# A change to a kernel

A Trainium2 kernel in Tile. Each change is traced through the code before it is run; then its result is given, and at the end why.

## The inputs

From the reference program:

~~~python
D_MODEL = 1024
BATCH = 1
SEQ = 512
DEPTH = 2
DEC_BATCH = 8
DEC_SEQ = 1
PAST_LEN = 4096
PAGE_SIZE = 128
N_EVEN = (DEPTH + 1) // 2
N_ODD = DEPTH // 2
CONV_W = 4
CHUNK = 64
EPS = 1e-6
GDN_HEADS = 8
GDN_DK = 128
GDN_DV = 128
GDN_KW = GDN_HEADS * GDN_DK
GDN_VW = GDN_HEADS * GDN_DV
GDN_CONV_DIM = 2 * GDN_KW + GDN_VW
GLA_HEADS = 4
GLA_DK = D_MODEL // 2 // GLA_HEADS
GLA_DV = D_MODEL // GLA_HEADS
GLA_KW = GLA_HEADS * GLA_DK
GLA_VW = GLA_HEADS * GLA_DV
GLA_RANK = 16
GLA_TAU = 16.0
SSD_DI = 2 * D_MODEL
SSD_P = 64
SSD_HEADS = SSD_DI // SSD_P
SSD_N = 128
SSD_G = 4
SSD_CONV_DIM = SSD_DI + 2 * SSD_G * SSD_N
EVEN_SPLITS = (GDN_KW, GDN_KW, GDN_VW, GDN_VW, GDN_HEADS, GDN_HEADS, GLA_KW, GLA_KW, GLA_VW, GLA_VW, GLA_RANK)
EVEN_IN = sum(EVEN_SPLITS)
EVEN_OUT = GDN_VW + GLA_VW
ODD_SPLITS = (SSD_DI, SSD_CONV_DIM, SSD_HEADS)
ODD_IN = sum(ODD_SPLITS)
kernel_name = 'hybrid_gdn_gla_ssd_decode_step'
_first_inputs = setup_inputs
~~~

The reference program's inputs, by name, type and shape:

~~~text
x_prompt: float32 [1, 512, 1024]
x_sample: float32 [8, 1, 1024]
state_gdn_conv: float32 [1, 8, 3, 3072]
state_gdn: float32 [1, 8, 8, 128, 128]
state_gla: float32 [1, 8, 4, 128, 256]
state_ssd_conv: float32 [1, 8, 3, 3072]
state_ssd: float32 [1, 8, 32, 64, 128]
e_pre_g: float32 [1, 1024]
e_post_g: float32 [1, 1024]
e_w_in: float32 [1, 1024, 7200]
e_conv_w: float32 [1, 4, 3072]
e_conv_b: float32 [1, 3072]
gdn_a_log: float32 [1, 8]
gdn_dt_bias: float32 [1, 8]
gdn_norm_g: float32 [1, 128]
gla_w_lr: float32 [1, 16, 512]
gla_b_lr: float32 [1, 512]
gla_norm_g: float32 [1, 256]
e_w_out: float32 [1, 2048, 1024]
o_pre_g: float32 [1, 1024]
o_post_g: float32 [1, 1024]
o_w_in: float32 [1, 1024, 5152]
ssd_conv_w: float32 [1, 4, 3072]
ssd_conv_b: float32 [1, 3072]
ssd_dt_bias: float32 [1, 32]
ssd_a_log: float32 [1, 32]
ssd_d: float32 [1, 32]
ssd_norm_g: float32 [1, 2048]
o_w_out: float32 [1, 2048, 1024]
~~~

## The kernel

This version passes the check below. Parts that the changes do not touch are left out, as marked.

~~~python
from contextlib import ExitStack
import concourse.bass as bass
import concourse.tile as tile
from concourse import mybir
from concourse._compat import with_exitstack
from concourse.masks import make_identity
F32 = mybir.dt.float32
F32R = mybir.dt.float32r
BF16 = mybir.dt.bfloat16
U8 = mybir.dt.uint8
AF = mybir.ActivationFunctionType
ALU = mybir.AluOpType
MULT, ADD, SUB, MIN, MAX, POW = ALU.mult, ALU.add, ALU.subtract, ALU.min, ALU.max, ALU.pow
P = 128
D = 1024
NK = D // P
TP = 512
NS = 8
T = TP + NS
HALF = (slice(0, 256), slice(256, T))
GROUPS = ((0, 1), (2, 3, 4))
C = 128
NC = TP // C
EPS = 1e-6
GH = 8
LH = 4
SH = 32
SG = 4
E_K, E_V, E_GG, E_B, E_A = 1024, 2048, 3072, 4096, 4104
E_LQ, E_LK, E_LV, E_LG, E_LR = 4112, 4624, 5136, 6160, 7184
O_X, O_B, O_C, O_DT = 2048, 4096, 4608, 5120
DKS = float(128 ** -0.5)
POOL_SPLIT = ((0, 8), (5, 8), (3, 8), (0, 8))
NXR = 2
PSET = ()
HEADN = 2
HEADT = ("dec", 2)
BG = 5
WARM = 17
AT = (2, 4, 6, 6, 7)
WEN = "dp"
STAGE = ("st", 4)
FINE = 0
SLOW = (3, 4)
SQD = ((0, 0), (1, 0), (2, 0), (3, 0))
SHARE = ((0, 0),(1,0), (2, 0), (3, 0), (4, 0)), ((0, 0), (2, 0))
LAST = (5, {7: ("dec", 2), 6: ("st",), 5: ("mix",)}), (4, {7: ("dec", 2), 6: ("st",)})
ALIAS = {}
# ... lines 49 to 93 left out
):
# ... lines 95 to 97 left out
    cst = ctx.enter_context(tc.tile_pool(name="cst", bufs=1))
    wrk = ctx.enter_context(tc.tile_pool(name="wrk", bufs=1))
    drm = ctx.enter_context(tc.tile_pool(name="drm", bufs=1, space=bass.MemoryType.DRAM))
    psm = ctx.enter_context(tc.tile_pool(name="psm", bufs=1, space=bass.MemoryType.PSUM))
    BUFS = {
# ... lines 103 to 105 left out
    npo = [0]
    phase = [0]
    PBUFS = {"pj": 2, "po": 1, "pf": 1, "pr": 2, "px": 1, "ps": 1}
    uid = [0]
    def sb(shape, dt=F32, tag="f1"):
        uid[0] += 1
        return wrk.tile(shape, dt, name=f"{tag}_{uid[0]}", tag=tag, bufs=BUFS[tag])
    def const(shape, name, dt=F32):
        return cst.tile(shape, dt, name=name)
    def bank(tag):
        uid[0] += 1
        if tag == "ps" and phase[0] == 2:
            tag = "pr"
        if tag == "pc":
            tag = "ps"
        if tag == "po":
            tag = ("po", "pf")[npo[0] % 2 if phase[0] < 2 else 0]
            npo[0] += 1
        return psm.tile([P, 512], F32, name=f"{tag}_{uid[0]}", tag=tag, bufs=PBUFS[tag])
    def scratch(shape, name):
        return drm.tile(shape, F32, name=name)
    def c4(ap):
        return ap.rearrange("p (c t) -> p c t", c=NC)
    def bc3(ap, n):
        return ap.unsqueeze(2).to_broadcast([ap.shape[0], ap.shape[1], n])
    def tt(eng, out, a, b, op):
        eng.tensor_tensor(out, a, b, op=op)
    def stt(out, a, s, b, op0, op1):
        dve.scalar_tensor_tensor(out, a, s, b, op0=op0, op1=op1)
    def chunk(c):
        return slice(c * C, (c + 1) * C)
    def chunk_sums(out, src):
        for c in range(NC):
            dve.tensor_tensor_scan(out[:, chunk(c)], ones[0:src.shape[0], :], src[:, chunk(c)], 0.0, op0=MULT, op1=ADD)
    def load_rows(main, extra, tags, between=None):
        rows = []
        for i in range(NC + 1):
            if i == 2 and between:
                between()
            src = main[i * P:(i + 1) * P, :] if i < NC else extra
            rows.append([])
            for q in range(2):
                xt = sb([P, TP], tag=tags[2 * i + q])[0:src.shape[0], :]
                dma(xt, src[:, q * TP:(q + 1) * TP])
                rows[i].append(xt)
        return rows
    def load_w(w, row0, col0):
        raw = sb([P, NK, P], tag="raw")
        dma(raw, w[row0:row0 + D, col0:col0 + P].rearrange("(k p) c -> p k c", p=P))
        return raw
    def xblock(rows, i, k):
        return rows[i][k // 4][:, (k % 4) * P:(k % 4 + 1) * P]
# ... lines 158 to 172 left out
    def early():
        dma(grow, e_pre_g[0].rearrange("(t f) -> t f", f=P))
        first.append(load_w(e_w_in[0], 0, E_K))
    xrow = load_rows(x_prompt[0], x_sample[:, 0, :], ["kq"] * 8 + ["ap"] * 2, early)
    wsm = sb([P, NK, P], tag="raw")
# ... lines 178 to 197 left out
    def load_wk(w, ks, col0):
        raw = sb([P, NK, P], tag="raw")
        for h in range(2):
            src = w[ks[4 * h] * P:(ks[4 * h] + 4) * P, col0:col0 + P]
            dma(raw[:, 4 * h:4 * h + 4], src.rearrange("(k p) c -> p k c", p=P))
        return raw
# ... lines 204 to 208 left out
    PJ = ["pj", "pj"]
    def split_w(raw, tag="w", parts=1, fine=None):
        out = []
        for r in range(parts):
# ... lines 213 to 221 left out
            act.activation(wh, rv, AF.Copy)
            n_, m_ = POOL_SPLIT[3 if phase[0] == 0 and bg else phase[0]]
            m_ = m_ * n // NK if (nsplit[0] % 10 in PSET if PSET and phase[0] == 2 else n_ and nsplit[0] % n_ == n_ - 1) else 0
            for eng, k in ((dve, slice(0, n - m_)), (pool, slice(n - m_, n))):
                if k.start < k.stop:
# ... lines 227 to 230 left out
    def project_half(wts, rhs, b):
        ps = bank(PJ[npj[0] % len(PJ)])[:, 0:HALF[b].stop - HALF[b].start]
        npj[0] += 1
        for k in range(NK):
            uh, ul = rhs[k]
            wh, wl = wts[k]
            pe.matmul(ps, wh, uh[b], start=(k == 0), stop=False)
            pe.matmul(ps, wh, ul[b], start=False, stop=False)
            i0 = pe.matmul(ps, wl, uh[b], start=False, stop=(k == NK - 1))
        lastmm[:] = [i0.ins]
        return ps
    def project(wts, rhs):
        return [project_half(wts, rhs, b) for b in range(2)]
    def split_tile(tag):
        if tag == "u":
            return sb([P, 256], F32R, tag="ua"), sb([P, T - 256], F32R, tag="ub")
        t = sb([P, T], F32R, tag=tag)
        return t[:, HALF[0]], t[:, HALF[1]]
    def tick():
        for _ in range(BG):
            if bg and next(bg[0], None) is None:
                bg.pop(0)
    def drain():
        while bg:
            if next(bg[0], None) is None:
                bg.pop(0)
    later = []
    def run_later():
        for s in later:
            s[0] -= 1
        for s in [s for s in later if s[0] <= 0]:
            later.remove(s)
            with tc.issue_after(lastmm[0]):
                s[1]()
    def proj(w, col0, rhs, row0=0):
        tick()
        r = project(split_w(load_w(w, row0, col0)), rhs)
        run_later()
        return r
    def hsl(ap, b):
        return ap[:, HALF[b]]
    def rsqrt_cols(out, ssum, scale, eps):
        pool.tensor_scalar(out, ssum, scale, eps, op0=MULT, op1=ADD)
        return pool.tensor_tensor(out, out, nhalf[0:out.shape[0], 0:out.shape[1]], op=POW)
    def norm_turn(rows, out, gain, tags, shared=False):
# ... lines 276 to 278 left out
        def scales(c):
            n = P if c < NC else NS
            for q in range(2):
                if shared and q == 0:
                    junk = sb([P, TP], BF16, tag="dec")
                    dve.scalar_tensor_tensor(junk[0:n, :], rows[c][q], 1.0 / D, rows[c][q], op0=MULT, op1=MULT, accum_out=ss[0:n, c, q:q + 1])
                elif (c, q) in SQD:
                    dve.scalar_tensor_tensor(out[c][q], rows[c][q], 1.0 / D, rows[c][q], op0=MULT, op1=MULT, accum_out=ss[0:n, c, q:q + 1])
                else:
                    junk = sb([P, TP], BF16, tag="jk")
                    act.activation(junk[0:n, :], rows[c][q], AF.Square, scale=1.0 / 32.0, accum_out=ss[0:n, c, q:q + 1])
            if shared and c in SLOW:
                tt(pool, rs[0:n, c:c + 1], ss[0:n, c, 0:1], ss[0:n, c, 1:2], ADD)
                pool.tensor_scalar(rs[0:n, c:c + 1], rs[0:n, c:c + 1], 1.0, EPS, op0=MULT, op1=ADD)
            else:
                stt(rs[0:n, c:c + 1], ss[0:n, c, 0:1], EPS, ss[0:n, c, 1:2], ADD, ADD)
            norms.append(pool.tensor_tensor(rs[0:n, c:c + 1], rs[0:n, c:c + 1], nhalf[0:n, 0:1], op=POW))
        def half(b, between={}):
            for c in GROUPS[b]:
                if not (shared and b):
                    scales(c)
            for q in range(2):
                for c in GROUPS[b]:
                    dve.tensor_scalar(out[c][q], rows[c][q], rs[0:rows[c][q].shape[0], c:c + 1], None, op0=MULT)
            for k in range(NK):
                ps = bank(("po", "pr")[k % 2 if shared else b])
                for i, c in enumerate(GROUPS[b]):
                    n = P if c < NC else NS
                    pe.transpose(ps[:, i * P:i * P + n], xblock(out, c, k), ident[0:n, 0:n])
                pv = ps[:, 0:HALF[b].stop - HALF[b].start]
                uh, ul = u[k]
                i1 = act.activation(uh[b], pv, AF.Copy, scale=gain(k))
                i2 = dve.scalar_tensor_tensor(ul[b], pv, gain(k), uh[b].bitcast(F32), op0=MULT, op1=SUB)
                for f in between.get(k, ()):
                    with tc.issue_after(i1.ins), tc.issue_after(i2.ins):
                        f()
        return u, half, scales
    u0, half, scales = norm_turn(xrow, xrow, lambda k: gpre[:, k:k + 1], ["u"] * NK, True)
    wts = [split_w(first[0], fine=(dve, pool))]
    between = {k: [] for k in range(NK)}
    for k, f in zip(AT, (lambda: wts.append(split_w(wsm, fine=WE)), lambda: scales(2), lambda: scales(3), lambda: scales(4), lambda: half(1))):
        between[k].append(f)
    WE = {"pp": (pool, pool), "dp": (dve, pool), "dd": (dve, dve), "pd": (pool, dve)}[WEN]
    half(0, between)
    xrs = [const([P, 3 + T], f"xr{i}") for i in range(NXR)]
    for xr in xrs:
        pool.memset(xr[:, 0:3], 0.0)
    xri = [0]
    sm = sb([P, T], tag="smt")
    for b in range(2):
        for i, dst in ((0, xrs[0][:, 3:3 + T]), (1, sm)):
            ph = project_half(wts[i], u0, b)
            i1 = act.activation(hsl(dst, b), ph, AF.Copy)
    start = ExitStack()
    start.enter_context(tc.issue_after(lastmm[0]))
    start.enter_context(tc.issue_after(i1.ins))
    vps = bank("pr")
    for j, n in ((2, nv), (0, 120), (1, 120)):
        pe.transpose(vps[:, j * P:j * P + n], vrow[j][0:n, :], ident[0:n, 0:n])
    vcol = const([P, nv], "vcol")
    act.activation(vcol, vps[:, 2 * P:2 * P + nv], AF.Copy)
    vhalf = const([P, nv], "vhalf")
    act.activation(vhalf, vps[:, 2 * P:2 * P + nv], AF.Copy, scale=0.5)
    cvw = [const([P, 120], f"cvw{j}") for j in range(2)]
    for j in range(2):
        act.activation(cvw[j], vps[:, j * P:j * P + 120], AF.Copy, scale=0.5)
    start.close()
    def vec(nm, i=0, half=False):
        t = vhalf if half else vcol
        return t[:, voff[nm] + i:voff[nm] + i + 1]
    last1 = const([P, P], "last1")
    pool.memset(last1, 0.0)
    pool.affine_select(last1, last1, pattern=[[0, P]], compare_op=ALU.not_equal, fill=1.0,
                       base=-(P - 1), channel_multiplier=1)
    tri1 = const([P, P], "tri1")
    pool.memset(tri1, 1.0)
    pool.affine_select(tri1, tri1, pattern=[[1, P]], compare_op=ALU.is_ge, fill=0.0,
                       base=0, channel_multiplier=-1)
    tri = tri1.unsqueeze(1).to_broadcast([P, NC, P])
    tri8 = const([P, P], "tri8", U8)
    with tc.issue_after(norms[-1].ins):
        pool.tensor_copy(tri8, tri1)
    gsc = const([P, 4], "gsc")
    pool.memset(gsc, 0.0)
    dma(gsc[32:40, 0:1], gdn_dt_bias.rearrange("o h -> h o"))
    dma(gsc[32:40, 1:2], gdn_a_log.rearrange("o h -> h o"))
    dma(gsc[0:32, 2:3], ssd_dt_bias.rearrange("o h -> h o"))
    dma(gsc[0:32, 3:4], ssd_a_log.rearrange("o h -> h o"))
    drow = const([P, SH], "drow")
    dma(drow, ssd_d.to_broadcast([P, SH]))
    dcol = const([P, 16], "dcol")
    for hh in range(2):
        pool.tensor_copy(dcol[hh * 64:(hh + 1) * 64, :], drow[hh * 64:(hh + 1) * 64, hh:SH:2])
    def conv_history(state, cw, name):
        hp = sb([P, 24, NS], tag="hp")
        for g in range(3):
            rows = sb([24, D], tag="st")
            dma(rows, state[0, :, :, g * D:(g + 1) * D].rearrange("b i f -> (b i) f"))
            ps = bank("ps")
            for t in range(8):
                pe.transpose(ps[:, t * 24:(t + 1) * 24], rows[:, t * P:(t + 1) * P], ident[0:24, 0:24])
            pv = ps[:, 0:192].rearrange("p (t b i) -> p t b i", t=8, b=NS)
            dst = hp[:, g * 8:(g + 1) * 8, :]
            tmp = sb([P, 8, NS], tag="sms")
            for i in range(3):
                w = bc3(cw[:, i * 24 + g * 8:i * 24 + (g + 1) * 8], NS)
                if i == 0:
                    tt(dve, dst, pv[:, :, :, 0], w, MULT)
                else:
                    tt(dve, tmp, pv[:, :, :, i], w, MULT)
                    tt(dve, dst, dst, tmp, ADD)
        tt(pool, hp, hp, bc3(cw[:, 96:120], NS), ADD)
        return hp
    def conv(halves, j, cw, hp, tail, dst):
        xr = xrs[xri[0] % NXR]
        xri[0] += 1
        a = bank("pf") if phase[0] == 2 else sb([P, TP], tag="f1")
        for b in range(2) if halves else ():
            act.activation(hsl(xr[:, 3:3 + T], b), halves[b], AF.Copy)
        act.activation(a, xr[:, 3:3 + TP], AF.Identity, scale=cw[:, 72 + j:73 + j], bias=cw[:, 96 + j:97 + j])
        act.activation(tail[:, :, j], halves[1][:, 253:264] if halves else xr[:, TP:TP + 11], AF.Copy)
        for i in range(3):
            stt(a, xr[:, i:i + TP], cw[:, i * 24 + j:i * 24 + j + 1], a, MULT, ADD)
        th = sb([P, TP], tag="f1")
        act.activation(th, a, AF.Tanh)
        stt(dst[:, 0:TP], th, 1.0, a, ADD, MULT)
    def conv_samples(tail, cw, hp, j0, n, step, dst):
        js = slice(j0, j0 + step * (n - 1) + 1, step)
        a = sb([P, n, NS], tag="sms")
        tt(pool, a, tail[:, 3:11, js].rearrange("p b j -> p j b"), bc3(cw[:, 72:96][:, js], NS), MULT)
        tt(pool, a, a, hp[:, js, :], ADD)
        th = sb([P, n, NS], tag="sms")
        act.activation(th, a, AF.Tanh)
        tt(pool, th, th, a, MULT)
        tt(pool, dst, th, a, ADD)
    def conv_states(tail, hist, out_p, out_s):
        dma(out_s[0, :, 0:2, :], hist[0, :, 1:3, :])
        for c0, n in ((0, 3), (3, 4), (7, 4)):
            ps = bank("ps")
            pe.transpose(ps[0:n * 24, 0:P], tail[:, c0:c0 + n].rearrange("p c t -> p (c t)"), ident)
            rows = sb([n * 24, P], tag="row")
            act.activation(rows, ps[0:n * 24, 0:P], AF.Copy)
            if c0 == 0:
                dma(out_p[0, 0].rearrange("c (t f) -> (c t) f", f=P), rows)
            else:
                for c in range(n):
                    dma(out_s[0, c0 - 3 + c, 2, :].rearrange("(t f) -> t f", f=P), rows[c * 24:(c + 1) * 24, :])
    def gate(halves, g=None):
        g = g or sb([P, T], tag="vg")
        th = sb([P, T], tag="f1")
        for b in range(2) if halves else ():
            act.activation(hsl(g, b), halves[b], AF.Copy)
        act.activation(th, g, AF.Tanh, scale=0.5)
        stt(g, th, 1.0, g, ADD, MULT)
        return g
    def conv_gate(w, cols, rhs, j, cw, hp, tail, dst, last):
        if not last:
            conv(proj(w, cols[0], rhs), j, cw, hp, tail, dst)
            return gate(proj(w, cols[1], rhs))
        tick()
        wts = [split_w(load_w(w, 0, c)) for c in cols]
        into = xrs[xri[0] % NXR][:, 3:3 + T], sb([P, T], tag="vg")
        for b in range(2):
            for i in range(2):
                ph = project_half(wts[i], rhs, b)
                act.activation(hsl(into[i], b), ph, AF.Copy)
        conv(None, j, cw, hp, tail, dst)
        return gate(None, into[1])
    def log_sigmoid(z_, tag):
        e_ = sb([P, T], tag=tag)
        w_ = sb([P, T], tag=tag)
        stt(e_, z_, -1.0, z_, MULT, MIN)
        act.activation(e_, e_, AF.Exp)
        dve.tensor_scalar(w_, e_, 1.0, None, op0=ADD)
        stt(e_, w_, -1.0, e_, ADD, SUB)
        act.activation(w_, w_, AF.Ln)
        tt(pool, w_, w_, e_, SUB)
        stt(z_, z_, 0.0, w_, MIN, SUB)
    wlr = sb([P, TP], tag="c2")
    pool.memset(wlr, 0.0)
    dma(wlr[64:80, :], gla_w_lr[0])
    zg = sb([P, T], tag="dec")
    dve.tensor_scalar(zg, sm, gsc[:, 0:1], -1.0, op0=ADD, op1=MULT)
    log_sigmoid(zg, "dec")
    ea = const([P, 1], "ea")
    with tc.issue_after(i1.ins):
        act.activation(ea, gsc[:, 1:2], AF.Exp)
    dve.tensor_scalar(zg, zg, ea, None, op0=MULT)
    smg = sb([P, T], tag="ch")
    act.activation(smg, sm, AF.Copy)
    chunk_sums(smg[32:40, 0:TP], zg[32:40, 0:TP])
    gdr = scratch([GH, TP], "gdr")
    dma(gdr, smg[32:40, 0:TP])
    sdr = scratch([2, GH, NS], "sdr")
    dma(sdr[0], sm[0:8, TP:T])
    dma(sdr[1], zg[32:40, TP:T])
    sbc = sb([P, 2, GH, NS], tag="c5")
    dma(sbc, sdr.unsqueeze(0).to_broadcast([P, 2, GH, NS]))
    ps = bank("pr")
    for c in range(NC):
        pe.transpose(ps[:, chunk(c)], smg[:, chunk(c)], ident)
    gcol = const([P, NC, GH], "gcol")
    beta = const([P, NC, GH], "beta")
    act.activation(gcol, c4(ps)[:, :, 32:40], AF.Copy)
    act.activation(beta, c4(ps)[:, :, 0:8], AF.Exp, scale=-1.0)
    dve.tensor_scalar(beta, beta, 1.0, None, op0=ADD)
    dve.reciprocal(beta, beta)
    ps = bank("pr")
    pe.matmul(ps[:, 0:32], last1, gcol.rearrange("p c h -> p (c h)"), start=True, stop=True)
    glast = const([P, NC, GH], "glast")
    kdc = const([P, NC, GH], "kdc")
    neg = const([P, NC, GH], "neg")
    pv = ps[:, 0:32].rearrange("p (c h) -> p c h", c=NC)
    act.activation(glast, pv, AF.Exp)
    tt(dve, kdc, pv, gcol, SUB)
    act.activation(kdc, kdc, AF.Exp)
    act.activation(neg, gcol, AF.Exp)
    dve.tensor_scalar(neg, neg, -1.0, None, op0=MULT)
    sbeta = const([P, GH, NS], "sbeta")
    seg = const([P, GH, NS], "seg")
    act.activation(sbeta, sbc[:, 0], AF.Exp, scale=-1.0)
    dve.tensor_scalar(sbeta, sbeta, 1.0, None, op0=ADD)
    dve.reciprocal(sbeta, sbeta)
    act.activation(seg, sbc[:, 1], AF.Exp)
    with tc.issue_after(lastmm[0]), tc.issue_after(i1.ins):
        hpe = conv_history(state_gdn_conv, cvw[0], "hpe")
    taile = sb([P, 11, 24], tag="tail")
    odr = scratch([16, P, TP], "odr")
    kept = {}
    osm = sb([P, 16, NS], tag="c5")
    ccol = const([P, NC, GH], "ccol")
    sqk = const([P, NC, GH], "sqk")
    oeps = const([P, NC, GH], "oeps")
    skq = sb([P, GH, NS, 2], tag="c5")
    svg = sb([P, 2, GH, NS], tag="c5")
    udr = scratch([GH, NC, 4, 32, 32], "udr")
    mdr = scratch([GH, NC, 4, 32, 32], "mdr")
    kq, am, eg = {}, {}, {}
    def gdn_matrices(h):
        rb = sb([P, TP], tag="pre")
        dma(rb, gdr[h:h + 1, :].to_broadcast([P, TP]))
        dm = sb([P, NC, C], tag="pre")
        tt(pool, dm, bc3(gcol[:, :, h], C), c4(rb), SUB)
        act.activation(dm, dm, AF.Relu)
        act.activation(dm, dm, AF.Exp, scale=-1.0)
        pool.affine_select(dm, dm, pattern=[[0, NC], [1, C]], compare_op=ALU.is_ge, fill=0.0,
                           base=0, channel_multiplier=-1)
        act.activation(rb, rb, AF.Exp)
        k_, q_ = kq[h]
        qsq = sb([P, TP], tag="pre")
        act.activation(qsq, q_[:, 0:TP], AF.Square)
        pq = bank("px")
        for c in range(NC):
            pe.matmul(pq[:, c:c + 1], qsq[:, chunk(c)], ones[:, 0:1], start=True, stop=True)
        dve.tensor_scalar(oeps[:, :, h], pq[:, 0:NC], EPS * P, EPS * EPS * P, op0=MULT, op1=ADD)
        um = sb([P, NC, C], tag="ap")
        pm = sb([P, NC, C], tag="ap")
        ssk = sb([P, NC], tag="smp")
        rec = sb([P, NC], tag="smp")
        junk = sb([P, C], BF16, tag="jd")
        pk = bank("pr")
        for c in range(NC):
            pe.matmul(pk[:, chunk(c)], k_[:, chunk(c)], k_[:, chunk(c)], start=True, stop=True)
        for c in range(NC):
            dve.scalar_tensor_tensor(junk, pk[:, chunk(c)], 1.0, ident, op0=MULT, op1=MULT, accum_out=ssk[:, c:c + 1])
# ... lines 544 to 552 left out
        for c in range(NC):
            pe.matmul(pk[:, chunk(c)], k_[:, chunk(c)], q_[:, chunk(c)], start=True, stop=True)
        tt(dve, pm, c4(pk), dm, MULT)
        tt(dve, q_[:, 0:TP], q_[:, 0:TP], rb, MULT)
        am[h] = um, pm
    def gdn_qk(h):
        kq[h] = sb([P, T], tag="kq"), sb([P, T], tag="kq")
        for m, col in ((0, E_K), (1, 0)):
            conv(proj(e_w_in[0], col + h * P, u0) if h + m else None, (8 if m == 0 else 0) + h, cvw[0], hpe, taile, kq[h][m])
        gdn_matrices(h)
# ... lines 563 to 578 left out
    def gdn_inverse(h):
# ... lines 580 to 594 left out
        for a, b in tops:
            act.activation(y[b, :, left], ps[b, :, left], AF.Copy, scale=-1.0)
        ps = bank("px")[:, 0:256].rearrange("p (c t) -> p c t", c=NC)
        for c in range(NC):
# ... lines 599 to 610 left out
        y = sb([P, NC, 64], tag="inv")
        act.activation(y[hi], ps[hi], AF.Copy, scale=-1.0)
        ps = bank("px")[:, 0:256].rearrange("p (c t) -> p c t", c=NC)
        for c in range(NC):
# ... lines 615 to 618 left out
    def gdn_chain(heads):
# ... lines 620 to 633 left out
        for c in range(NC):
# ... lines 635 to 641 left out
            for i, (h, vT, g) in enumerate(heads):
                pu = bank("pr")
                pe.matmul(pu[:, 0:C], am[h][0][:, c, :], vss[i][:, c, :], start=True, stop=True)
                us.append(sb([P, C], tag="u1"))
                act.activation(us[i], pu[:, 0:C], AF.Copy, scale=ccol[:, c, h:h + 1])
            for i, (h, vT, g) in enumerate(heads):
                pd = bank("pr")
# ... lines 649 to 670 left out
                pe.transpose(pt[:, chunk(c)], on[:, c, :], ident)
            of = sb([P, T], tag="of")
            stt(of[:, 0:TP], pt, vec("gdng", 0, True), g[:, 0:TP], MULT, MULT)
            if h < 6:
                dma(odr[h], of[:, 0:TP])
            else:
                kept[h] = of
    def gdn_samples(h0):
        hs = slice(h0, h0 + 4)
        n = 4 * NS
        kv, qv = skq[:, hs, :, 0], skq[:, hs, :, 1]
        for j0, dst in ((8, kv), (0, qv), (16, svg[:, 0, hs])):
            conv_samples(taile, cvw[0], hpe, j0 + h0, 4, 1, dst)
        sq = sb([P, 3, 4, NS], tag="sms")
        tt(pool, sq[:, 0], kv, kv, MULT)
        tt(pool, sq[:, 1], qv, qv, MULT)
        tt(pool, sq[:, 2], kv, qv, MULT)
        ps = bank("ps")
        pe.matmul(ps[:, 0:3 * n], ones, sq.rearrange("p a h b -> p (a h b)"), start=True, stop=True)
        rk = sb([P, 3, 4, NS], tag="sms")
        act.activation(rk.rearrange("p a h b -> p (a h b)"), ps[:, 0:3 * n], AF.Copy)
        r_k = rk[:, 0].rearrange("p h b -> p (h b)")
        rsqrt_cols(r_k, r_k, 1.0, EPS)
        dve.tensor_scalar(rk[:, 1], rk[:, 1], EPS * P, EPS * EPS * P, op0=MULT, op1=ADD)
        tt(dve, rk[:, 2], rk[:, 2], rk[:, 0], MULT)
        kn = sb([P, 4, NS], tag="sms")
        tt(dve, kn, kv, rk[:, 0], MULT)
        er = sb([P, 4, NS], tag="sms")
        tt(dve, er, seg[:, hs], rk[:, 0], MULT)
        oo = sb([P, 4, NS], tag="sms")
        kqw = skq[:, hs].rearrange("p h b m -> p (h b m)")
        for h in range(h0, h0 + 4):
            j = h - h0
            w0 = min(16 * j, 32)
            st = sb([P, NS, C], tag="st")
            dma(st, state_gdn[0, :, h].rearrange("b d e -> d b e"))
            ps = bank("ps")
            for b in range(NS):
                r = slice(b % 4 * 32, b % 4 * 32 + 32)
                pe.matmul(ps[r, b // 4 * C:b // 4 * C + C], kqw[:, w0:w0 + 32], st[:, b, :], start=True, stop=True)
            rows = sb([P, 256], tag="row")
            act.activation(rows, ps[:, 0:256], AF.Copy)
            ps = bank("ps")
            for r in range(2):
                pe.transpose(ps[:, r * P:(r + 1) * P], rows[:, r * P:(r + 1) * P], ident)
            pv = ps[:, 16 * j - w0:16 * j - w0 + 272].rearrange("p (b x) -> p b x", x=34)[:, :, 0:2]
            eb = seg[:, h, :]
            uu = sb([P, NS], tag="sms")
            tt(dve, uu, pv[:, :, 0], er[:, j], MULT)
            tt(dve, uu, svg[:, 0, h], uu, SUB)
            tt(dve, uu, uu, sbeta[:, h, :], MULT)
            t2 = sb([P, NS], tag="sms")
            tt(dve, oo[:, j], pv[:, :, 1], eb, MULT)
            tt(pool, t2, rk[:, 2, j], uu, MULT)
            tt(pool, oo[:, j], oo[:, j], t2, ADD)
            ps = bank("ps")
            pe.transpose(ps[0:NS, 0:P], uu, ident)
            ur = sb([NS, 256], tag="row")
            act.activation(ur[:, 0:P], ps[0:NS, 0:P], AF.Copy)
            ud = scratch([NS, P], f"ud{h}")
            dma(ud, ur[:, 0:P])
            ubc = sb([P, NS, C], tag="sb")
            dma(ubc, ud.unsqueeze(0).to_broadcast([P, NS, C]))
            tt(pool, st, st, bc3(eb, C), MULT)
            tt(dve, ubc, ubc, bc3(kn[:, j], C), MULT)
            tt(dve, st, st, ubc, ADD)
            dma(gdn_s[0, :, h].rearrange("b d e -> d b e"), st)
        tt(pool, sq[:, 0], oo, oo, MULT)
        ps = bank("ps")
        pe.matmul(ps[:, 0:n], ones, sq[:, 0].rearrange("p h b -> p (h b)"), start=True, stop=True)
        rr = sb([P, n], tag="sms")
        stt(rr, ps[:, 0:n], 1.0 / 128.0, rk[:, 1].rearrange("p h b -> p (h b)"), MULT, ADD)
        tt(pool, rr, rr, nhalf[:, 0:n], POW)
        tt(pool, oo, oo, rr.rearrange("p (h b) -> p h b", h=4), MULT)
        stt(osm[:, hs], oo, vec("gdng", 0, True), svg[:, 1, hs], MULT, MULT)
    def gla_decay(h):
        la = sb([P, T], tag="dec")
        for b in range(2):
            ps = bank("px")
            pv = ps[:, 0:HALF[b].stop - HALF[b].start]
            pe.matmul(pv, wlr[:, h * P:(h + 1) * P], hsl(sm, b), start=True, stop=True)
            act.activation(hsl(la, b), pv, AF.Identity, bias=vec("glab", h))
        log_sigmoid(la, "dec")
        dve.tensor_scalar(la, la, 1.0 / 16.0, None, op0=MULT)
        b_ = sb([P, TP], tag="dec")
        chunk_sums(b_, la[:, 0:TP])
        mid = c4(b_)[:, :, 63:64]
        e1 = sb([P, T], tag="dec")
        e2 = sb([P, T], tag="dec")
        tt(dve, c4(e2[:, 0:TP]), c4(b_), mid.to_broadcast([P, NC, C]), SUB)
        act.activation(e1[:, 0:TP], e2[:, 0:TP], AF.Exp)
        act.activation(e2[:, 0:TP], e2[:, 0:TP], AF.Exp, scale=-1.0)
        pool.memset(e1[:, TP:T], 1.0)
        pool.memset(e2[:, TP:T], 1.0)
        em = sb([P, NC], tag="smc")
        al = sb([P, NC], tag="smc")
        el = sb([P, NC], tag="smc")
        act.activation(em, c4(b_)[:, :, 63], AF.Exp)
        act.activation(al, c4(b_)[:, :, 127], AF.Exp)
        pool.tensor_copy(el, c4(e1[:, 0:TP])[:, :, 127])
        las = sb([P, NS], tag="smc")
        act.activation(las, la[:, TP:T], AF.Exp)
        return e1, e2, em, al, el, las
    def gla_head(h, dec):
        e1, e2, em, al, el, las = dec
        sg = sb([P, 6, NS], tag="sg")
        vtok = []
        for s in range(2):
            v_ = sb([P, T], tag="vg")
            hv = proj(e_w_in[0], E_LV + h * 256 + s * P, u0)
            for b in range(2):
                act.activation(hsl(v_, b), hv[b], AF.Copy)
            pool.tensor_copy(sg[:, 2 + s], v_[:, TP:T])
            ps = bank("pr")
            for c in range(NC):
                pe.transpose(ps[:, chunk(c)], v_[:, chunk(c)], ident)
            vk = sb([P, NC, C], tag="ch")
            act.activation(vk, c4(ps), AF.Copy)
            vtok.append(vk)
        q_ = sb([P, T], tag="kqg")
        k_ = sb([P, T], tag="kqg")
        hv = proj(e_w_in[0], E_LQ + h * P, u0)
        for b in range(2):
            act.activation(hsl(q_, b), hv[b], AF.Copy, scale=DKS)
        tt(dve, q_, q_, e1, MULT)
        hv = proj(e_w_in[0], E_LK + h * P, u0)
        for b in range(2):
            act.activation(hsl(k_, b), hv[b], AF.Copy)
        tt(dve, k_, k_, e2, MULT)
        pool.tensor_copy(sg[:, 0], q_[:, TP:T])
        pool.tensor_copy(sg[:, 1], k_[:, TP:T])
        ps = bank("pr")
        for c in range(NC):
            pe.transpose(ps[:, chunk(c)], k_[:, chunk(c)], ident)
        kt = sb([P, NC, C], tag="ch")
        act.activation(kt, c4(ps), AF.Copy)
        ps = bank("pr")
        for c in range(NC):
            pe.matmul(ps[:, chunk(c)], k_[:, chunk(c)], q_[:, chunk(c)], start=True, stop=True)
        pm = sb([P, NC, C], tag="ch")
        pool.memset(pm, 0.0)
        dve.copy_predicated(pm, tri8.unsqueeze(1).to_broadcast([P, NC, P]), c4(ps))
        so = sb([P, NC], tag="smc")
        s_ = None
        pos = []
        for c in range(NC):
            cs = chunk(c)
            if c % 2 == 0:
                pos.append(bank("po"))
            po = pos[-1][:, (c % 2) * 256:(c % 2) * 256 + 256]
            if c:
                sp = sb([P, 256], tag="sp")
                act.activation(sp, s_, AF.Copy, scale=em[:, c:c + 1])
            pd = bank("pr")
            for s in range(2):
                es = slice(s * P, (s + 1) * P)
                pe.matmul(pd[:, es], kt[:, c, :], vtok[s][:, c, :], start=True, stop=True)
            sn = sb([P, 256], tag="s2")
            act.activation(sn, pd[:, 0:256], AF.Copy, scale=el[:, c:c + 1])
            if c:
                stt(sn, s_, al[:, c:c + 1], sn, MULT, ADD)
            for s in range(2):
                es = slice(s * P, (s + 1) * P)
                pe.matmul(po[:, es], pm[:, c, :], vtok[s][:, c, :], start=True, stop=(c == 0))
                if c:
                    pe.matmul(po[:, es], q_[:, cs], sp[:, es], start=False, stop=True)
            s_ = sn
            for k in range(2) if c % 2 else ():
                junk = sb([P, 256], BF16, tag="jk")
                act.activation(junk, pos[-1][:, k * 256:k * 256 + 256], AF.Square, accum_out=so[:, c - 1 + k:c + k])
        dma(gla_p[0, 0, h], s_)
        r = sb([P, NC], tag="smc")
        rsqrt_cols(r, so, 1.0 / 256.0, EPS)
        on = [sb([P, NC, C], tag="ch") for _ in range(2)]
        for g in range(2):
            for s in range(2):
                tt(dve, on[s][:, 2 * g:2 * g + 2, :], pos[g].rearrange("p (c s e) -> p c s e", c=2, s=2)[:, :, s, :],
                   bc3(r[:, 2 * g:2 * g + 2], C), MULT)
        def turn_out(s, g):
            pt = bank("pr")
            for c in range(NC):
                pe.transpose(pt[:, chunk(c)], on[s][:, c, :], ident)
            of = sb([P, T], tag="of")[:, 0:TP]
            stt(of, pt, vec("glag", s, True), g[:, 0:TP], MULT, MULT)
            dma(odr[8 + 2 * h + s], of)
        for s in range(2):
            g = gate(proj(e_w_in[0], E_LG + h * 256 + s * P, u0))
            pool.tensor_copy(sg[:, 4 + s], g[:, TP:T])
            later.append([1, lambda s=s, g=g: turn_out(s, g)])
        ps = bank("ps")
        for s in range(2):
            pe.transpose(ps[0:NS, s * P:(s + 1) * P], sg[:, 2 + s], ident)
        vr = sb([NS, 256], tag="row")
        act.activation(vr, ps[0:NS, 0:256], AF.Copy)
        vd = scratch([NS, 256], f"vd{h}")
        dma(vd, vr)
        qs = sb([P, 2, NS], tag="sms")
        tt(pool, qs[:, 0], sg[:, 0], las, MULT)
        tt(pool, qs[:, 1], sg[:, 0], sg[:, 1], MULT)
        ps = bank("ps")
        pe.matmul(ps[:, 0:NS], ones, qs[:, 1], start=True, stop=True)
        qk = sb([P, NS], tag="sms")
        act.activation(qk, ps[:, 0:NS], AF.Copy)
        pq = bank("ps")
        for hb in range(2):
            b0 = hb * 4
            st = sb([P, 4, 256], tag="st")
            dma(st, state_gla[0, b0:b0 + 4, h].rearrange("b d e -> d b e"))
            for b in range(4):
                pe.matmul(pq[b * 32:b * 32 + 32, hb * 256:hb * 256 + 256],
                          qs[:, 0, b0 + b:b0 + b + 1].to_broadcast([P, 32]), st[:, b, :], start=True, stop=True)
            vb = sb([P, 4, 256], tag="sb")
            dma(vb, vd[b0:b0 + 4].unsqueeze(0).to_broadcast([P, 4, 256]))
            for b in range(4):
                act.activation(st[:, b, :], st[:, b, :], AF.Copy, scale=las[:, b0 + b:b0 + b + 1])
                stt(st[:, b, :], vb[:, b, :], sg[:, 1, b0 + b:b0 + b + 1], st[:, b, :], MULT, ADD)
            dma(gla_s[0, b0:b0 + 4, h].rearrange("b d e -> d b e"), st)
        os_ = sb([P, 2, NS], tag="smh")
        rows = sb([P, TP], tag="sb")
        act.activation(rows, pq, AF.Copy)
        pq = bank("ps")
        for r in range(4):
            pe.transpose(pq[:, r * P:(r + 1) * P], rows[:, r * P:(r + 1) * P], ident)
        act.activation(os_.rearrange("p s (r b) -> p r s b", r=2), pq.rearrange("p (r s b x) -> p r s b x", r=2, s=2, x=32)[:, :, :, :, 0], AF.Copy)
        qv = sb([P, 2, NS], tag="sms")
        tt(pool, qv, sg[:, 2:4], qk.unsqueeze(1).to_broadcast([P, 2, NS]), MULT)
        tt(pool, os_, os_, qv, ADD)
        later.append([3, lambda: gla_sample_norm(h, os_, sg)])
    def gla_sample_norm(h, os_, sg):
        sq = sb([P, 2, NS], tag="sms")
        tt(pool, sq, os_, os_, MULT)
        ps = bank("ps")
        for s in range(2):
            pe.matmul(ps[:, 0:NS], ones, sq[:, s, :], start=(s == 0), stop=(s == 1))
        rr = sb([P, NS], tag="sms")
        dve.tensor_scalar(rr, ps[:, 0:NS], 1.0 / 256.0, EPS, op0=MULT, op1=ADD)
        tt(pool, rr, rr, nhalf[:, 0:NS], POW)
        tt(pool, os_, os_, rr.unsqueeze(1).to_broadcast([P, 2, NS]), MULT)
        tt(pool, os_, os_, sg[:, 4:6], MULT)
        tt(pool, osm[:, 8 + 2 * h:10 + 2 * h], os_, bc3(vhalf[:, voff["glag"]:voff["glag"] + 2], NS), MULT)
    def gdn_pair(h0):
        heads = []
        for h in (h0, h0 + 1):
            vT = sb([P, T], tag="vg")
            g = conv_gate(e_w_in[0], (E_V + h * P, E_GG + h * P), u0, 16 + h, cvw[0], hpe, taile, vT, h == GH - 1)
            pool.tensor_copy(svg[:, 1, h], g[:, TP:T])
            heads.append((h, vT, g))
        gdn_chain(heads)
    def gdn_front(w):
        for h in range(4 * w, 4 * w + 4):
            if h == 4 * w + 2:
                dec = gla_decay(2 * w)
            gdn_qk(h)
        bg.append(gdn_blocks(4 * w))
        gla_head(2 * w, dec)
        drain()
# ... lines 927 to 943 left out
    def load_rhs(dr, smp, ks, tags, stage, m):
        rhs = [(split_tile(tags[j][0]), split_tile(tags[j][1])) for j in range(NK)]
        for b in range(2):
            n = HALF[b].stop - HALF[b].start
            for j in range(0, NK, m):
                k = ks[j]
                if k in kept:
                    for i in range(m) if b else ():
                        pool.tensor_copy(kept[k + i][:, TP:T], smp[:, k + i, :])
                    xs = [hsl(kept[k + i], b) for i in range(m)]
                else:
                    x_ = sb([P, m, 256 + NS], tag=stage)
# ... lines 956 to 959 left out
                for i in range(m):
                    uh, ul = rhs[j + i]
                    i1 = act.activation(uh[b], xs[i], AF.Copy)
                    i2 = (pool if i % 2 else dve).tensor_tensor(ul[b], xs[i], uh[b].bitcast(F32), op=SUB)
        lastsp[:] = [i1.ins, i2.ins]
        for k in ks:
            kept.pop(k, None)
        return rhs
    def out_project(w, dr, smp, ks, gname, rtags, ptags, mid, side, add, ltags, share, last, done):
# ... lines 969 to 984 left out
        def column_sums(ps, at, src, b):
            for c in GROUPS[b]:
                n = P if c < NC else NS
                pe.matmul(ps[0:n, at + c:at + c + 1], src[:, c * P:c * P + n], ones[:, 0:1], start=True, stop=True)
        def parts_of(b):
            return ((P, slice(2 * b, 2 * b + 2)), (NS, slice(NC, NC + 1)))[0:1 + b]
        for i, b in [(i, b) for i in range(NK - late) for b in range(2)] + [(i, b) for b in range(2) for i in range(NK - late, NK)]:
            if b == 0:
                wts[i] = split_w(load_wk(w, ks[1], i * P), *lates.get(i, ()))
            if b == 0 or i >= NK - late:
                sqs[i] = sb([P, T], tag="f1") if i else acc
                ogs[i] = sb([P, T], tag="ch")
            if i % 4 == 0:
                for c in GROUPS[b]:
                    obs[c] = bank(("po", "po", "pr", "pr", "ps")[c])
            hv = project_half(wts[i], rhs, b)
            if i == 1 and b == 1:
                with tc.issue_after(lastmm[0]), tc.issue_after(lastsp[0]):
                    side()
            o = part[i][b]
            tt(dve, o, o, hv, ADD)
            act.activation(hsl(sqs[i], b), o, AF.Square)
            act.activation(hsl(ogs[i], b), o, AF.Copy, scale=vec(gname, i))
            for c in GROUPS[b]:
                n = P if c < NC else NS
                pe.transpose(obs[c][0:n, (i % 4) * P:(i % 4 + 1) * P], ogs[i][:, c * P:c * P + n], ident)
            if 0 < i < NK - late and b == 1:
                tt(pool, acc, acc, sqs[i], ADD)
            elif NK - late <= i < NK - 1:
                tt(pool, hsl(acc, b), hsl(acc, b), hsl(sqs[i], b), ADD)
            if i == 3:
                for c in GROUPS[b]:
# ... lines 1017 to 1025 left out
            if i == NK - 1:
# ... lines 1027 to 1031 left out
                for q in range(2):
                    for c in GROUPS[b]:
                        n = P if c < NC else NS
                        if (c, q) in share:
                            act.activation(low[c], low[c], AF.Copy, scale=rs[0:n, c:c + 1])
                            tt(pool, rows[c][0], low[c], rows[c][0], ADD)
                        else:
# ... lines 1039 to 1041 left out
    def next_layer(b, rows, low):
        for c in GROUPS[b]:
            n = P if c < NC else NS
            nrm[c][0] = low[c]
            for q in range(2):
                dma(hdr[c * P:c * P + n, q * TP:(q + 1) * TP], rows[c][q])
        turn(b, rows)
    RT = ["pre"] * 3 + ["inv"] * 4 + ["of"] * 3
    nrm = [[None, None] for c in range(NC + 1)]
    turns = []
    def turn(b, rows):
        if not turns:
            for c in range(NC + 1):
                n = P if c < NC else NS
                nrm[c][1] = sb([P, TP], tag="ap")[0:n, :]
            turns.append(norm_turn(rows, nrm, lambda k: vec("opre", k), ["u"] * (NK - 1) + ["smt"]))
        turns[0][1](b)
    def after_gdn():
        gdn_samples(4)
    phase[0] = 1
    out_project(e_w_out[0], odr, osm, ((0, 1, 2, 3, 8, 9, 10, 11), (12, 13, 14, 15, 4, 5, 6, 7)), "epost",
                ([("u", "u")] * NK, [("kq", "ap")] * 4 + [("vg", "vg")] * 4), ["kq"] * 4 + ["ap"] * 4,
# ... lines 1064 to 1066 left out
    PJ.append("px")
    phase[0] = 2
    hpo = hpo[0]
    nsplit[0] = HEADN
    wsm1 = sb([P, NK, P], tag="raw")
# ... lines 1072 to 1076 left out
    for b in range(2):
        for i in range(3):
            ph = project_half(wts[i], u1, b)
            if i == 0:
                dve.tensor_scalar(hsl(z2, b), ph, gsc[:, 2:3], -1.0, op0=ADD, op1=MULT)
            else:
                act.activation(hsl(xrs[(xri[0] + i - 1) % NXR][:, 3:3 + T], b), ph, AF.Copy)
    log_sigmoid(z2, "pre")
    sd = sb([P, T], tag="ch")
    ea1 = const([P, 1], "ea1")
    with tc.issue_after(i1.ins):
        act.activation(ea1, gsc[:, 3:4], AF.Exp)
    pool.memset(sd, 0.0)
# ... lines 1090 to 1123 left out
    def sample_norm(g):
# ... lines 1125 to 1129 left out
        sr = sb([P, 2, NS], tag="sms")
        dve.reduce_sum(sr, sq.rearrange("p g j b -> p g b j"), axis=mybir.AxisListType.X)
        ps = bank("ps")
        pe.matmul(ps[:, 0:16], ones, sr.rearrange("p g b -> p (g b)"), start=True, stop=True)
# ... lines 1134 to 1140 left out
    def ssd_group(g):
# ... lines 1142 to 1176 left out
        def sample_x(p):
            gs = slice(4 * g + 2 * p, 4 * g + 2 * p + 2)
            xs = sb([P, 2, NS], tag="sms")
            conv_samples(tailo, cvw[1], hpo, gs.start, 2, 1, xs)
            xd_ = xds[:, 2 * p:2 * p + 2]
            tt(pool, xd_, xs, sc2[:, 0, gs], MULT)
            tt(pool, xs, xs, bc3(dcol[:, gs], NS), MULT)
            xb = sb([P, 2, NS], tag="sms")
            tt(pool, xb, xd_, bcv.unsqueeze(1).to_broadcast([P, 2, NS]), MULT)
            tt(pool, ysm[:, gs], xs, xb, ADD)
        def sample_state(j):
# ... lines 1188 to 1191 left out
            for q in range(2):
                tt(pool, tmp[:, 4 * q:4 * q + 4], bcb[1][q], st[:, 4 * q:4 * q + 4], MULT)
            dve.reduce_sum(ysr[:, j], tmp, axis=mybir.AxisListType.X)
            tmp = sb([P, NS, P], tag="sb")
            for q in range(2):
                tt(pool, tmp[:, 4 * q:4 * q + 4], bcb[0][q], bc3(xds[:, j, 4 * q:4 * q + 4], P), MULT)
            for b in range(NS):
                act.activation(st[:, b], st[:, b], AF.Copy, scale=sc2[:, 1, pr, b:b + 1])
            tt(dve, st, st, tmp, ADD)
            dma(ssd_s[0, :, 2 * pr:2 * pr + 2].rearrange("b h p n -> (h p) b n"), st)
# ... lines 1202 to 1208 left out
        def samples(j):
            if g < SG - 1:
                sample_state(j)
            else:
                left.append(lambda: sample_state(j))
        yt, xd, gts = [], [], []
        for j in range(4):
# ... lines 1216 to 1232 left out
            for c in range(na):
                for hh in range(2):
                    act.activation(xdt[:, c, hh], px[:, c, hh], AF.Copy, scale=dtl[:, c, h0 + hh:h0 + hh + 1])
            if na < NC:
                tt(dve, xdt[:, na:], px[:, na:], dtl[:, na:, h0:h0 + 2].unsqueeze(3).to_broadcast([P, NC - na, 2, 64]), MULT)
# ... lines 1238 to 1246 left out
            for hh in range(2):
# ... lines 1248 to 1251 left out
                for c in range(NC):
                    act.activation(rb[:, chunk(c)], rb[:, chunk(c)], AF.Relu, scale=-1.0, bias=lamc[:, c, h:h + 1])
                act.activation(rb, rb, AF.Exp, scale=-1.0)
                tt(dve, c4(rb), c4(rb), cbm, MULT)
            for c in range(NC):
                for hh in range(2):
                    pe.matmul(po[hh * 64:hh * 64 + 64, chunk(c)], xdt[:, c, hh, :], rbs[hh][:, chunk(c)], start=True, stop=True)
            yt.append(sb([P, T], tag="of"))
# ... lines 1260 to 1328 left out
    def after_ssd():
        for f in left:
            f()
    def finish(b, rows, low):
        for c in GROUPS[b]:
            dst = y_prompt[0, c * P:(c + 1) * P, :] if c < NC else y_sample[:, 0, :]
            for q in range(2):
                dma(dst[:, q * TP:(q + 1) * TP], rows[c][q])
    phase[0] = 1
    out_project(o_w_out[0], ydr, ysm, (range(NK), range(NK, 2 * NK)), "opost",
                ([("u", "u")] * NK, [("kq", "ap")] * NK), ["vg"] * NK,
                after_ssd, lambda: conv_states(tailo, state_ssd_conv, ssd_conv_p, ssd_conv_s),
                lambda: load_rows(hdr[0:TP], hdr[TP:T], RT), ["vg"] * 4 + ["of"], SHARE[1], LAST[1], finish)
_INS = [
# ... lines 1343 to 1347 left out
_OUTS = [
# ... lines 1349 to 1352 left out
def kernel(**inputs):
    import numpy as _np
    import concourse.bacc as _bacc
    import concourse.tile as _tile
    from concourse import mybir as _mybir
    from concourse.bass_utils import run_bass_kernel_spmd as _run
    nc = _bacc.Bacc("TRN2", target_bir_lowering=False, num_devices=1, dynamic_dma_scratch_size=1024)
    arrays, args = {}, []
    for name in _INS:
        a = _np.ascontiguousarray(inputs[name])
        arrays[f"in_{name}_dram"] = a
        args.append(nc.dram_tensor(f"in_{name}_dram", a.shape, _mybir.dt.from_np(a.dtype), kind="ExternalInput").ap())
    for i, shape in enumerate(_OUTS):
        args.append(nc.dram_tensor(f"out_{i}_dram", shape, F32, kind="ExternalOutput").ap())
# ... lines 1367 to 1371 left out
~~~

## The check

Each version is built for the chip and then run in the instruction-level simulator with its race detector on. The run must end, and the outputs must be finite and agree with the reference within bounds. A version can fail by a data race, a semaphore race, a deadlock, NaN or inf, wrong values, a read of memory that it has not written, or a refusal by the build. The simulator fills memory that was never written with NaN and refuses most reads of bytes that still belong to an earlier tile. Tile gives a tile its slot at its first write; tiles of one tag take their slots in the order in which the code first writes them, while other ready work may be reordered; a deadlock over slots is found when the kernel is built.

## Change 1, to the kernel above

~~~diff
--- before.py
+++ after.py
@@ -389,18 +389,27 @@
                     tt(dve, dst, dst, tmp, ADD)
         tt(pool, hp, hp, bc3(cw[:, 96:120], NS), ADD)
         return hp
+    tanhs = []
+    def evict(out, halves, **kw):
+        for b in range(2):
+            i = act.activation(hsl(out, b), halves[b], AF.Copy, **kw)
+            while tanhs and b == 0:
+                tc.add_manual_dep(tanhs.pop(), i.ins.name, mybir.DependencyInfo(
+                    mybir.DependencyClass.NoSync, mybir.DependencyReason.DATA), reason="tanh behind the next copy")
     def conv(halves, j, cw, hp, tail, dst):
         xr = xrs[xri[0] % NXR]
         xri[0] += 1
         a = bank("pf") if phase[0] == 2 else sb([P, TP], tag="f1")
-        for b in range(2) if halves else ():
-            act.activation(hsl(xr[:, 3:3 + T], b), halves[b], AF.Copy)
+        if halves:
+            evict(xr[:, 3:3 + T], halves)
         act.activation(a, xr[:, 3:3 + TP], AF.Identity, scale=cw[:, 72 + j:73 + j], bias=cw[:, 96 + j:97 + j])
         act.activation(tail[:, :, j], halves[1][:, 253:264] if halves else xr[:, TP:TP + 11], AF.Copy)
         for i in range(3):
             stt(a, xr[:, i:i + TP], cw[:, i * 24 + j:i * 24 + j + 1], a, MULT, ADD)
         th = sb([P, TP], tag="f1")
-        act.activation(th, a, AF.Tanh)
+        i = act.activation(th, a, AF.Tanh)
+        if halves:
+            tanhs.append(i.ins)
         stt(dst[:, 0:TP], th, 1.0, a, ADD, MULT)
     def conv_samples(tail, cw, hp, j0, n, step, dst):
         js = slice(j0, j0 + step * (n - 1) + 1, step)
@@ -426,8 +435,8 @@
     def gate(halves, g=None):
         g = g or sb([P, T], tag="vg")
         th = sb([P, T], tag="f1")
-        for b in range(2) if halves else ():
-            act.activation(hsl(g, b), halves[b], AF.Copy)
+        if halves:
+            evict(g, halves)
         act.activation(th, g, AF.Tanh, scale=0.5)
         stt(g, th, 1.0, g, ADD, MULT)
         return g
@@ -778,8 +787,7 @@
         for s in range(2):
             v_ = sb([P, T], tag="vg")
             hv = proj(e_w_in[0], E_LV + h * 256 + s * P, u0)
-            for b in range(2):
-                act.activation(hsl(v_, b), hv[b], AF.Copy)
+            evict(v_, hv)
             pool.tensor_copy(sg[:, 2 + s], v_[:, TP:T])
             ps = bank("pr")
             for c in range(NC):
@@ -790,12 +798,10 @@
         q_ = sb([P, T], tag="kqg")
         k_ = sb([P, T], tag="kqg")
         hv = proj(e_w_in[0], E_LQ + h * P, u0)
-        for b in range(2):
-            act.activation(hsl(q_, b), hv[b], AF.Copy, scale=DKS)
+        evict(q_, hv, scale=DKS)
         tt(dve, q_, q_, e1, MULT)
         hv = proj(e_w_in[0], E_LK + h * P, u0)
-        for b in range(2):
-            act.activation(hsl(k_, b), hv[b], AF.Copy)
+        evict(k_, hv)
         tt(dve, k_, k_, e2, MULT)
         pool.tensor_copy(sg[:, 0], q_[:, TP:T])
         pool.tensor_copy(sg[:, 1], k_[:, TP:T])
~~~

### Trace

1. The diff, hunk by hunk.
 - Hunk 1a adds the list `tanhs` and `evict(out, halves, **kw)`. It issues two ScalarE copies from two projection banks, and on the copy with `b == 0` it empties `tanhs`, recording a NoSync edge per entry.
 - Hunk 1b: `conv` evicts through `evict(xr[:, 3:3 + T], halves)`, and appends its Tanh to `tanhs` when `halves` is given. It touches xr (constants, NXR = 2) and the tag `f1`.
 - Hunk 2: `gate` evicts through `evict(g, halves)`. It touches the tags `vg` and `f1`.
 - Hunk 3: `gla_head` evicts `v_` (tag `vg`).
 - Hunk 4: `gla_head` evicts `q_` (with `scale=DKS`) and `k_` (tag `kqg`).
 No shape, bank or buffer count changes.

2. Data of the new copies. `evict` runs b = 0, 1 with `hsl(out, b)` and `halves[b]`. HALF is 0:256 and 256:520, so widths are 256 and 264, matching `project_half`. `xr[:, 3:3 + T]` is 520 wide, and so are g, v_, q_ and k_. `scale=DKS` passes through kw. Each is the same PSUM-to-SBUF fp32 ScalarE copy as the removed line. No element is lost and no wait was removed, since Tile derives its semaphores from the accesses. Values are unchanged.

3. Names. `evict` and `tanhs` are defined before `conv`, and all users run later. `i` in `conv` is the loop variable of the taps, but it is reassigned only after that loop, so `tanhs.append(i.ins)` appends the Tanh. This closes.

4. Edge direction. The call is `tc.add_manual_dep(tanhs.pop(), i.ins.name, ...)`, with the reason "tanh behind the next copy". The Tanh comes first in the code, the copy later. An edge that held the copy behind the Tanh would restate code order on the same engine, whereas the stated purpose is that the Tanh follows the copy. So Tanh(n) must be issued after the first half copy of the next `evict`. It is an edge from an earlier instruction to a later one, and it is harmless only if that copy does not itself need anything that follows the Tanh. Both are on ScalarE, so NoSync is enough for order and no data passes between them.

5. First trips: `gdn_qk`. h = 0, m = 0 has `halves` None (`proj(...) if h + m else None`), so nothing is appended. At h = 0, m = 1 a Tanh is appended. The next evict is h = 1, m = 0 into the other xr. Does that copy need the Tanh? Its inputs are banks from `pj`, weights from `split_w`, and u0. Its output xr was last read two convs before, by stt taps that precede their own Tanh. The `a` tile of the next conv (`f1`) is first written by the Identity activation after the copy, so `f1` order (a, th, a', th') puts only a' behind th, and that agrees with the copy coming before both. The kq tile first written by `stt(dst[:, 0:TP], th, 1.0, a, ADD, MULT)` shares no tag with xr. `gdn_matrices` between them uses `px` and `pr`, not `pj`. With the printed lines no cycle is visible here.

6. Middle trip: the last q conv of a wave, followed by `gla_head`. After h = 3, m = 1 the next evict writes `v_` with tag `vg`. The pending Tanh leads to a write of a `kq` tile, not `vg`. Does the `v_` copy wait for a `vg` slot whose release follows that Tanh? In the first wave nothing printed before it uses `vg`. `bg` gets `gdn_blocks`, whose body is left out. No cycle is shown here.

7. `gdn_pair`, taken with h = h0 below 7. The lines are:
 `vT = sb([P, T], tag="vg")`
 `g = conv_gate(..., taile, vT, h == GH - 1)`.
 With `last` False, `conv_gate` runs
 `conv(proj(w, cols[0], rhs), j, cw, hp, tail, dst)` and then
 `return gate(proj(w, cols[1], rhs))`.
 In order of code:
 - (a) evict into xr, releasing any earlier Tanh;
 - (b) Identity into a, tail copy, three taps;
 - (c) Tanh into th, appended to `tanhs`;
 - (d) `stt(dst[:, 0:TP], th, 1.0, a, ADD, MULT)`, which is the first write of vT, a `vg` tile;
 - (e) the second projection;
 - (f) `g = g or sb([P, T], tag="vg")`, then `evict(g, halves)`, whose b = 0 copy is the first write of g, also a `vg` tile, and takes the pending Tanh from (c).

8. Question: can (f) be issued before (d)? Tile hands slots at the first write, and tiles of one tag are first written in the order of the code. vT comes first by (d), then g by (f). So (f) is behind (d). (d) reads `th`, so it is behind (c). The new edge puts (c) behind (f). The ring is (c) → (f) → (d) → (c). The number of `vg` buffers (BUFS is not printed) does not matter: a free slot does not let g take its slot before vT under that order.

9. Could another evict intervene between (c) and (f), so that the edge lands elsewhere? Between them lie (d) and `proj`'s `tick()`, `load_w`, `split_w`, matmuls and `run_later()`. The `later` entries printed, `turn_out` and `gla_sample_norm`, call no evict. `tick()` may advance `gdn_blocks`, which is left out. If `gdn_pair` itself runs inside that generator, an advance from within it cannot be told from these lines. An evict slipped in for every one of the seven pairs is not suggested by anything printed.

10. Is vT written before (c) by something else? `conv` writes dst only at (d), `gdn_pair` writes vT nowhere earlier, and the samples go to `svg`. So (d) is the first write. Before the change, (c) did not need (f), so (d) preceded (f) freely; the added edge alone makes the ring.

11. h = 7: `conv_gate` with `last` True calls `conv(None, ...)` and `gate(None, into[1])`. No Tanh is appended and no evict is called, so the ring is absent there. Heads 0 to 6 have it. The Tanh of `gate` is never appended, so it makes no ring.

12. Weighing. Values, names and shapes hold. The ring in `gdn_pair` rests on printed lines, and it holds on every schedule that keeps first-write order in `vg`. It needs no unlucky timing, and it would be met while the kernel is being scheduled. The remaining doubt is the left-out call site and an evict in between. The forecast is a deadlock over slots found at the build.

Verdict before the run: it deadlocks (chance of passing: 14 in 100).

### Result

The version deadlocked.

~~~text
DeadlockException: Deadlock detected!
Tile pj_477_2913 (needed by I-2914, InstMatmult from kernel.py::237) is waiting for a slot of tag 'pj' of pool 'psm' (bufs=2); all of that tag's slots are held by pj_469_2849, pj_470_2874.
Tile raw_573_3352 (needed by I-3353, InstDMACopy from kernel.py::154) is waiting for a slot of tag 'raw' of pool 'wrk' (bufs=2); all of that tag's slots are held by raw_558_3221, raw_565_3288.
Tile w_560_3224 (needed by I-3226, InstTensorTensor from kernel.py::132) is waiting for a slot of tag 'w' of pool 'wrk' (bufs=5); all of that tag's slots are held by w_475_2909, w_476_2910, w_485_2987, w_486_2988, w_559_3223.
If the tiles on a line above must be live at the same time, raise bufs= for their tag or give some of them another tag.
  line 1373, in kernel: with _tile.TileContext(nc, schedule_with_timeline_sim=True) as tc:
~~~

## Trying a fix

Step 8's ring, likely at the first pair after `gla_head`: pj_469 and pj_470 are the gate's halves, whose copy into `g` stays behind `vT`. The next head's pj_477 (I-2914) starves; the w and raw queues follow. `vT` needs a first write that does not depend on the Tanh.

~~~diff
--- before.py
+++ after.py
@@ -408,4 +408,6 @@
             stt(a, xr[:, i:i + TP], cw[:, i * 24 + j:i * 24 + j + 1], a, MULT, ADD)
         th = sb([P, TP], tag="f1")
+        if halves:
+            pool.memset(dst[:, 0:1], 0.0)
         i = act.activation(th, a, AF.Tanh)
         if halves:
~~~

The memset gives `dst` its slot without the Tanh, so `g` can be copied first and the Tanh follows as intended. `stt` later overwrites that column, so values stay. Placing it in `conv` covers every appended Tanh. No buffer is added, but `dst` holds its slot earlier. The left-out odd-layer call sites may hide another ring, for example through `px`, which joins `PJ` there; that is the main doubt. Chance of passing: 77 in 100.

The patched version passed the check.

The run confirms the ring over `vg`: giving `dst` its slot before the Tanh lets the build finish and the check pass; the patched version was not run on a chip. The patch cures the fault for the check and keeps every Tanh edge. It gives up a little: each `conv` with `halves` gets an extra Pool write and claims its slot earlier.

## Why change 1 failed

The deciding rule is stated in the check: tiles of one tag are first written in the order of the code. It kept g's copy behind vT's first write, and the number of `vg` buffers does not matter.

Before the change nothing held the Tanh behind that copy. It needed its input `a` and a slot for `th`, so `stt` could make vT's first write and g could follow. The memset makes that first write independent of `th`, and the order of first writes in the code stays as it was.

On a chip. The build stops while the instructions are being ordered, so no program exists and nothing reaches a chip.

The trace in hindsight. Steps 7, 8 and 10 decided it, and they hold. Step 4 took the edge's direction from its reason string; the deadlock, and the patched version, which passes with all edges kept, bear that reading out. Step 9 speaks of "seven pairs": heads 0 to 6 are seven heads, in four pairs with head 7. It left open an `evict` inside `gdn_blocks`, which is left out; the result settles that at least one ring closed, and the message does not itself name the head. Steps 5 and 6 leaned partly on left-out lines; the patched version keeps those q and k edges and builds. The trace did not foresee that `pj` would be the tag reported.

To carry over. When a manual edge puts an instruction behind a later one in Tile, check whether that later instruction, or anything it waits for, makes the first write of a tile whose tag was due an earlier first write that depends on the delayed instruction. If so the edge closes a ring whatever the buffer count, and the message may name only tags jammed behind it.
